# A change to a kernel

A Trainium2 kernel in raw Bass. Each change is traced through the code before it is run; then its result is given, and at the end why.

## The inputs

From the reference program:

~~~python
D_MODEL = 1024
BATCH = 1
SEQ = 2048
DEPTH = 1
DEC_BATCH = 1
DEC_SEQ = 64
PAST_LEN = 128
CHUNK = 64
EPS = 1e-6
NEG_INF = -1e30
MLA_HEADS = 8
MLA_NOPE = 64
MLA_ROPE = 32
MLA_V = 64
Q_LORA = 256
KV_LORA = 128
ROPE_BASE = 10000.0
MLA_SCALE = 1.0 / math.sqrt(MLA_NOPE + MLA_ROPE)
Q_BLOCK = 128
SWA_HEADS = 8
SWA_KV_HEADS = 2
SWA_GROUP = SWA_HEADS // SWA_KV_HEADS
SWA_HEAD_DIM = 64
WINDOW = 128
WIN_CHUNKS = WINDOW // CHUNK
SWA_SCALE = 1.0 / math.sqrt(SWA_HEAD_DIM)
N_BUCKETS = 32
MAX_DISTANCE = 128
D_FF = 2816
CONV_W = 3
MLA_WIDTH = MLA_HEADS * MLA_V
SWA_WIDTH = SWA_HEADS * SWA_HEAD_DIM
SWA_KV_WIDTH = SWA_KV_HEADS * SWA_HEAD_DIM
D_MIX = MLA_WIDTH + SWA_WIDTH
D_IN = Q_LORA + KV_LORA + MLA_ROPE + SWA_WIDTH + 2 * SWA_KV_WIDTH
IN_SPLIT_POINTS = (Q_LORA, Q_LORA + KV_LORA, Q_LORA + KV_LORA + MLA_ROPE,
                   Q_LORA + KV_LORA + MLA_ROPE + SWA_WIDTH,
                   Q_LORA + KV_LORA + MLA_ROPE + SWA_WIDTH + SWA_KV_WIDTH)
def setup_inputs(seed: int = 0) -> dict:
    key = jax.random.key(seed)
    ks = jax.random.split(key, 32)
    f32 = jnp.float32
    def nrm(k, shape, scale):
        return jax.random.normal(k, shape, f32) * scale
    def gain(k, n):
        return 1.0 + 0.05 * jax.random.normal(k, (DEPTH, n), f32)
    return {
        "x_prompt": nrm(ks[0], (BATCH, SEQ, D_MODEL), 1.0),
        "x_sample": nrm(ks[1], (DEC_BATCH, DEC_SEQ, D_MODEL), 1.0),
        "cache_mla_ckv": nrm(ks[2], (DEPTH, DEC_BATCH, PAST_LEN, KV_LORA), 1.0),
        "cache_mla_kpe": nrm(ks[3], (DEPTH, DEC_BATCH, PAST_LEN, MLA_ROPE), 1.0),
        "cache_swa_k": nrm(ks[4], (DEPTH, DEC_BATCH, WINDOW, SWA_KV_HEADS, SWA_HEAD_DIM), 1.0),
        "cache_swa_v": nrm(ks[5], (DEPTH, DEC_BATCH, WINDOW, SWA_KV_HEADS, SWA_HEAD_DIM), 1.0),
        "state_ffn_conv": nrm(ks[6], (DEPTH, DEC_BATCH, CONV_W - 1, 2 * D_FF), 1.0),
        "rel_bias": nrm(ks[7], (N_BUCKETS, SWA_HEADS), 0.2),
        "g_attn_pre": gain(ks[8], D_MODEL),
        "g_attn_post": gain(ks[9], D_MODEL),
        "g_ffn_pre": gain(ks[10], D_MODEL),
        "g_ffn_post": gain(ks[11], D_MODEL),
        "w_in": nrm(ks[12], (DEPTH, D_MODEL, D_IN), D_MODEL ** -0.5),
        "g_q": gain(ks[13], Q_LORA),
        "w_uq": nrm(ks[14], (DEPTH, Q_LORA, MLA_HEADS * (MLA_NOPE + MLA_ROPE)), Q_LORA ** -0.5),
        "g_kv": gain(ks[15], KV_LORA),
        "w_ukv": nrm(ks[16], (DEPTH, KV_LORA, MLA_HEADS * (MLA_NOPE + MLA_V)), KV_LORA ** -0.5),
        "swa_sinks": nrm(ks[17], (DEPTH, SWA_HEADS), 0.5),
        "w_out": nrm(ks[18], (DEPTH, D_MIX, D_MODEL), D_MIX ** -0.5),
        "w_up": nrm(ks[19], (DEPTH, D_MODEL, 2 * D_FF), D_MODEL ** -0.5),
        "conv_w": nrm(ks[20], (DEPTH, CONV_W, 2 * D_FF), CONV_W ** -0.5),
        "conv_b": nrm(ks[21], (DEPTH, 2 * D_FF), 0.01),
        "w_down": nrm(ks[22], (DEPTH, D_FF, D_MODEL), D_FF ** -0.5),
    }
def setup_inputs(seed=0):
    import zlib
    import numpy as np
    out = dict(_drawn_inputs(seed))
    spreads = {}
    factors = {'swa_sinks': 8.0, 'conv_b': 6.622}
    for name, (base, spread) in spreads.items():
        noise = np.random.default_rng([zlib.crc32(name.encode()), seed]).standard_normal(out[name].shape)
        drawn = base * np.exp(spread * noise) if base else spread * noise
        out[name] = __import__('jax').numpy.asarray(drawn.astype(out[name].dtype))
    for name, factor in factors.items():
        out[name] = (out[name] * factor).astype(out[name].dtype)
    return out
~~~

## The kernel

This version passes the check below. Parts that the changes do not touch are left out, as marked.

~~~python
from contextlib import ExitStack
import concourse.bass as bass
from concourse import mybir
ALU = mybir.AluOpType
ACT = mybir.ActivationFunctionType
F32 = mybir.dt.float32
F32R = mybir.dt.float32r
AX_X = mybir.AxisListType.X
P = 128
D_MODEL = 1024
SEQ = 2048
DEC = 64
PAST = 128
# ... lines 14 to 17 left out
NOPE = 64
ROPE = 32
V_DIM = 64
# ... lines 21 to 23 left out
MLA_SCALE = 1.0 / (NOPE + ROPE) ** 0.5
# ... lines 25 to 33 left out
KD = D_MODEL // P
KF = D_FF // P
BLOCKS = 5
TB = 424
TL = TOK - (BLOCKS - 1) * TB
TLP = TL - DEC
HALF = KF // 2
IN_TILES = 10
N_REL = WINDOW + 2 * CHUNK - 1
def project_inputs(nc, d):
    with ExitStack() as ctx:
        def sb(name, shape, dt=F32):
            return ctx.enter_context(nc.sbuf_tensor(name, shape, dt))
        def sem(name):
            return ctx.enter_context(nc.semaphore(name))
        SLOTS = 4
        RAWS = 2
        RING = 4
        NX = 24
        w_raw = sb("pi_w_raw", [P, RAWS, KD, P])
        w_hi = sb("pi_w_hi", [P, SLOTS, KD, P], F32R)
        w_lo = sb("pi_w_lo", [P, SLOTS, KD, P], F32R)
        x_raw = sb("pi_x_raw", [P, KD, TB])
        x_hi = sb("pi_x_hi", [P, 2, KD, TB], F32R)
        x_lo = sb("pi_x_lo", [P, 2, KD, TB], F32R)
        sq = sb("pi_sq", [P, 2, TB])
        zeros = sb("pi_zeros", [P, WINDOW])
        ones = sb("pi_ones", [P, P])
        ss = sb("pi_ss", [P, TB])
        rms = sb("pi_rms", [P, 2, TB])
# ... lines 64 to 70 left out
        gx = sb("pi_gx", [P, KD])
        eps_col = sb("pi_eps", [P, 1])
# ... lines 73 to 77 left out
        old_raw = sb("pi_old_raw", [P, PAST])
        old_hi = sb("pi_old_hi", [P, PAST], F32R)
        old_lo = sb("pi_old_lo", [P, PAST], F32R)
        turn = sb("pi_turn", [P, 2, TB])
        turned = sb("pi_turned", [P, 2, TB])
        ring = sb("pi_ring", [P, RING, 2, 512], F32R)
        acc = ctx.enter_context(nc.psum_tensor("pi_acc", [P, 2, 512], F32))
        st = ctx.enter_context(nc.psum_tensor("pi_st", [P, 2, 512], F32))
# ... lines 86 to 93 stand in the diff
        wx_hi_made = sem("pi_wx_hi_made")
        wx_split = sem("pi_wx_split")
        w_hi_made = sem("pi_w_hi_made")
        w_split = sem("pi_w_split")
        chunk_done = sem("pi_chunk_done")
        acc_free = sem("pi_acc_free")
        x_hi_made = sem("pi_x_hi_made")
        x_split = sem("pi_x_split")
        sq_made = sem("pi_sq_made")
        sq_added = sem("pi_sq_added")
        summed = [sem("pi_summed0"), sem("pi_summed1"), sem("pi_summed2")]
        rms_made = [sem("pi_rms0"), sem("pi_rms1"), sem("pi_rms2")]
# ... lines 106 to 125 left out
        block = ctx.enter_context(nc.Block())
        TILES = IN_TILES * BLOCKS
        def cols(b):
            return TB * b, TB if b < BLOCKS - 1 else TL
        PER = [("nope", i) for i in range(4)] + [("rope", g) for g in range(2)] + \
# ... lines 131 to 137 stand in the diff
            if b > 0:
                for e in after[j]:
                    one(b - 1, e)
        def last_expansions(one):
            for e in range(len(PER)):
                one(BLOCKS - 1, e)
            for e in range(len(OLD)):
                one(BLOCKS, e)
        def item(b, e):
            return PER[e] if b < BLOCKS else OLD[e]
# ... lines 148 to 151 left out
            return 10 * b + e + 1
        def width(b, e):
            kind, _ = item(b, e)
            if kind in ("value", "old value"):
                return (cols(b)[1] // 4 if kind == "value" else PAST), 512
# ... lines 157 to 169 stand in the diff
                if b >= 2:
                    sp.wait_ge(ex_free, bank(b - 2, 6))
                for g in range(4):
                    sp.dma_start(rope[32 * g:32 * g + 32, b % 2, :, 0:n],
                                 d["rope_rows"][:, :, col:col + n]).then_inc(rope_in[b % 2], 16)
            def head_cols(lo, hi):
                return d["w_head"][:, :, lo:hi].rearrange("h p c -> p h c")
            for t in range(RAWS, SLOTS + 1):
                load_w(t)
            sp.wait_ge(made, 2)
            sp.dma_start(d["k_scr"][:, 0:WINDOW], zeros[:, 0:WINDOW]).then_inc(tail_out, 16)
            load_rope(0)
            sp.dma_start(old_raw[:], d["cache_ckv"]).then_inc(old_in, 16)
            def wx(lo, hi):
# ... lines 184 to 196 stand in the diff
                kind, i = item(b, e)
                _, slot, _ = place(b, e)
                rows, n = width(b, e)
                if kind == "rope":
# ... lines 201 to 203 left out
                c0 = cols(b)[0] if b < BLOCKS else TOK
# ... lines 205 to 215 left out
            for b in range(BLOCKS):
                col, n = cols(b)
                last = b == BLOCKS - 1
                for j in range(IN_TILES):
                    g = j % 2
                    t = IN_TILES * b + j
# ... lines 222 to 237 stand in the diff
                        sp.wait_ge(staged, 6 * b + j - 3)
                    if 4 <= j < 8:
                        sp.dma_start(d["q_scr"][j - 4][:, col:col + n], stage[:, g, 0:n]).then_inc(stored[g], 16)
                    if j == 8:
# ... lines 242 to 244 left out
                    if last and j >= 8:
# ... lines 246 to 249 left out
                    if j == 5 and b >= 1 and not last:
                        load_rope(b + 1)
            last_expansions(keep)
            sp.wait_ge(kpe_stored, 16 * BLOCKS)
            sp.wait_ge(ckv_stored, 16 * BLOCKS)
            for g in range(2):
                sp.wait_ge(stored[g], 16 * 3 * BLOCKS)
            total = len(PER) * BLOCKS + len(OLD)
            for s in range(RING):
                sp.wait_ge(ring_out[s], 16 * len(range(s, total, RING)))
# ... lines 260 to 271 stand in the diff
                    act.wait_ge(rstd_made[1], b + 1)
                act.activation(rms[:, min(kind, 1), 0:n], st[:, min(kind, 1), 0:n], ACT.Sqrt, bias=eps_col[:, 0:1],
# ... lines 274 to 283 stand in the diff
                _, slot, uses = place(b, e)
                rows, n = width(b, e)
                if kind in ("value", "old value"):
                    return
                if uses:
                    act.wait_ge(ring_out[slot], 16 * uses)
                if kind == "rope":
                    act.wait_ge(turn_done, 2 * b + i + 1)
                    src = turned[:, i, 0:n]
                else:
# ... lines 294 to 311 stand in the diff
                for j in range(IN_TILES):
                    t = IN_TILES * b + j
                    if t + SLOTS - 1 < TILES and t > 0:
                        w_hi_of(t + SLOTS - 1)
                    if j == 0 and b > 0:
                        root(0, b, n, D_MODEL)
                    if 1 <= j <= KD and not last:
                        x_tile(b + 1, j - 1, 1 - par)
                    if j == 2:
# ... lines 321 to 331 stand in the diff
                            act.wait_ge(ex_done, BANKS * b)
                        for m in range(3):
                            act.wait_ge(lat_done, 3 * b + m + 1)
                            act.activation(lat_hi[:, m, 0:n], lat[:, m, 0:n], ACT.Copy).then_inc(lat_hi_made, 1)
                    expansions(b, j, split_high)
            last_expansions(split_high)
        @block.gpsimd
        def _(pool):
# ... lines 340 to 360 stand in the diff
                dve.wait_ge(x_hi_made, 8 * b + k + 1)
                dve.scalar_tensor_tensor(out=x_lo[:, par, k], in0=x_raw[:, k, 0:TB], scalar=gx[:, k:k + 1],
                                         in1=x_hi[:, par, k].bitcast(F32), op0=ALU.mult,
                                         op1=ALU.subtract).then_inc(x_split, 1)
            def invert(kind, b, n):
                dve.wait_ge(rms_made[kind], b + 1)
                dve.reciprocal(rstd[:, min(kind, 1), 0:n], rms[:, min(kind, 1), 0:n]).then_inc(rstd_made[kind], 1)
                dve.wait_ge(rstd_made[kind], b + 1)
            def rope_low(b, i):
# ... lines 370 to 372 left out
                dve.tensor_tensor(ring[:, slot, 1, 0:w], turned[:, i, 0:w], ring[:, slot, 0, 0:w].bitcast(F32),
                                  ALU.subtract).then_inc(turn_lo, 1)
            def split_low(b, e):
# ... lines 376 to 385 left out
                if kind == "rope":
# ... lines 387 to 391 left out
                    for part in range(2):
                        dve.wait_ge(ex_done, first + part + 1)
                        dve.tensor_tensor(turn[:, part, 0:n], ex[:, (first + part) % 4, 0:n],
                                          rope[:, b % 2, part, 0:n], ALU.mult).then_inc(ex_free, 1)
# ... lines 396 to 401 left out
                dve.wait_ge(ring_hi, highs(b, e))
                dve.tensor_tensor(ring[0:rows, slot, 1, 0:n], ex[0:rows, bank(b, e) % 4, 0:n],
                                  ring[0:rows, slot, 0, 0:n].bitcast(F32), ALU.subtract).then_inc(ex_free, 1)
            def split_low_in_turn(b, e):
# ... lines 406 to 424 stand in the diff
                def product_times_rstd(j, out, sem_, rows=slice(0, P)):
                    dve.wait_ge(chunk_done, IN_TILES * b + j + 1)
                    dve.tensor_tensor(out, acc[rows, j % 2, 0:n], rstd[rows, 0, 0:n], ALU.mult).then_inc(sem_, 1)
                for j in range(IN_TILES):
                    g = j % 2
                    t = IN_TILES * b + j
                    if t + SLOTS - 1 < TILES and t > 0:
                        w_lo_of(t + SLOTS - 1)
                    if j == 0 and b > 0:
                        invert(0, b, n)
                    if j < 2:
                        product_times_rstd(j, lat[:, j, 0:n], acc_free)
                    if 1 <= j <= KD and not last:
                        x_tile(b + 1, j - 1, 1 - par)
# ... lines 439 to 442 left out
                    if j == 3:
                        if b:
                            dve.wait_ge(kpe_stored, 16 * b)
                        product_times_rstd(3, kp[64:P, 0, 0:n], kp_made, slice(64, P))
# ... lines 447 to 455 left out
                                          ALU.add).then_inc(kpe_made, 1)
                    if j >= 4:
                        if 3 * b + (j - 4) // 2:
                            dve.wait_ge(stored[g], 16 * (3 * b + (j - 4) // 2))
# ... lines 460 to 472 stand in the diff
                    if j == 9:
                        for m in range(3):
                            dve.wait_ge(lat_hi_made, 3 * b + m + 1)
                            dve.tensor_tensor(lat_lo[:, m, 0:n], lat[:, m, 0:n], lat_hi[:, m, 0:n].bitcast(F32),
                                              ALU.subtract).then_inc(lat_split, 1)
                    expansions(b, j, split_low_in_turn)
            last_expansions(split_low_in_turn)
        @block.tensor
        def _(pe):
            pe.wait_ge(made, 3)
            def total(kind, parts, n):
                for m, part in enumerate(parts):
                    mm = pe.matmul(st[:, min(kind, 1), 0:n], ones[:], part, start=(m == 0), stop=(m == len(parts) - 1))
                mm.then_inc(summed[kind], 1)
            def three(out, lhs_hi, lhs_lo, rhs_hi, rhs_lo, first=True, last=True):
                pe.matmul(out, lhs_hi, rhs_hi, start=first, stop=False)
                pe.matmul(out, lhs_hi, rhs_lo, start=False, stop=False)
                return pe.matmul(out, lhs_lo, rhs_hi, start=False, stop=last)
            def from_queries(out, at, step, n):
                for m in range(2):
                    mm = three(out, wx_hi[:, at + step * m], wx_lo[:, at + step * m], lat_hi[:, m, 0:n],
                               lat_lo[:, m, 0:n], m == 0, m == 1)
                return mm
            def expand(b, e):
                kind, i = item(b, e)
                rows, n = width(b, e)
                if e == 0:
                    if b == 0:
                        pe.wait_ge(wx_split, 4)
                    if b < BLOCKS:
                        pe.wait_ge(lat_split, 3 * b + 3)
                at = bank(b, e)
                for part in range(2 if kind == "rope" else 1):
                    if at + part >= 4:
                        pe.wait_ge(ex_free, at + part - 3)
                    out = ex[0:rows, (at + part) % 4, 0:n]
                    if kind == "nope":
                        mm = from_queries(out, i, 4, n)
                    elif kind == "rope":
                        mm = from_queries(out, 8 + 4 * part + i, 2, n)
                    elif kind == "key":
                        mm = three(out, wx_hi[:, 16 + i], wx_lo[:, 16 + i], lat_hi[:, 2, 0:n], lat_lo[:, 2, 0:n])
                    elif kind == "old key":
                        mm = three(out, wx_hi[:, 16 + i], wx_lo[:, 16 + i], old_hi[:], old_lo[:])
                    else:
                        vw_hi = wx_hi[:, 20:24].rearrange("p a c -> p (a c)")
                        vw_lo = wx_lo[:, 20:24].rearrange("p a c -> p (a c)")
                        if kind == "value":
                            c = slice(i * rows, (i + 1) * rows)
                            mm = three(out, lat_hi[:, 2, c], lat_lo[:, 2, c], vw_hi, vw_lo)
                        else:
                            mm = three(out, old_hi[:], old_lo[:], vw_hi, vw_lo)
                    mm.then_inc(ex_done, 1)
            for b in range(BLOCKS):
                n, par = cols(b)[1], b % 2
# ... lines 528 to 554 stand in the diff
                    expansions(b, j, expand)
            last_expansions(expand)
def window_attention(nc, d, ahead):
    with ExitStack() as ctx:
        def sb(name, shape, dt=F32):
            return ctx.enter_context(nc.sbuf_tensor(name, shape, dt))
        def sem(name):
            return ctx.enter_context(nc.semaphore(name))
# ... lines 563 to 587 left out
        sc = ctx.enter_context(nc.psum_tensor("wa_sc", [P, 4, 2, W2], F32))
        tr = ctx.enter_context(nc.psum_tensor("wa_tr", [P, 2, 4, P], F32))
        ov = ctx.enter_context(nc.psum_tensor("wa_ov", [P, HEADS, SWA_DIM], F32))
        tt = ctx.enter_context(nc.psum_tensor("wa_tt", [P, 4, P], F32))
        const_in = sem("wa_const_in")
# ... lines 593 to 651 left out
        def _(sp):
            sp.dma_start(ident[:], d["identity"]).then_inc(const_in, 16)
            sp.dma_start(onehot[:], d["onehot"]).then_inc(const_in, 16)
            sp.dma_start(rel[:], d["rel_bias"]).then_inc(const_in, 16)
            sp.dma_start(sink[:], d["sinks"]).then_inc(const_in, 16)
# ... lines 657 to 687 left out
            def store(t, p, n):
                sp.wait_ge(out_copied, t + 3)
                cols = bass.ds(t * P, P) if n == P else slice(SEQ, TOK)
# ... lines 691 to 704 left out
        def _(pool):
# ... lines 706 to 709 left out
            for g in range(2):
                pool.memset(ahead["v"][:, g, :, V_DIM * (1 - g):V_DIM * (2 - g)], 1.0).then_inc(rows_set, 1)
# ... lines 712 to 716 left out
        def _(pe):
            pe.wait_ge(const_in, 64)
# ... lines 719 to 725 left out
            def front(t, p, n):
                keys = W2 if n == P else WINDOW + DEC
                pe.wait_ge(qkv_in[p], 48 * nth(t, p) if n == P else 48 * (NT // 2) + 64)
                for q in range(4):
                    pe.wait_ge(biased, 4 * t + q + 1)
                    for e in range(2):
                        h = 2 * q + e
                        rows = slice(0, 64) if h < SWA_GROUP else slice(64, P)
                        mm = pe.matmul(sc[0:n, q, e, 0:keys], q_t[rows, p, h % 4, 0:n], k_t[rows, p, 0:keys],
                                       start=True, stop=True)
                    mm.then_inc(sc_done, 1)
# ... lines 737 to 745 left out
            def back(t, p, n):
                keys = (P, P if n == P else DEC)
                for g in range(4):
                    pe.wait_ge(exp_done, 8 * t + 2 * g + 2)
                    pe.wait_ge(tr_copied, 4 * t + g + 1)
                    for m in range(4):
                        half = m % 2
                        mm = pe.transpose(tr[0:keys[half], g % 2, m, 0:n],
                                          prob[0:n, p, 2 * g + m // 2, half * P:half * P + keys[half]],
                                          ident[0:n, 0:n])
                    mm.then_inc(tr_done, 1)
# ... lines 757 to 761 left out
            def values(t, p, n, keys, g):
# ... lines 763 to 768 left out
                for m in range(4):
                    h, half = 2 * g + m // 2, m % 2
                    kv = h // SWA_GROUP * SWA_DIM
                    src = ((v[:, 1 - p], v[:, p]) if n == P else (v_cache, v_new))[half]
                    mm = pe.matmul(ov[0:n, h], probT[0:keys[half], g, m, 0:n],
                                   src[0:keys[half], kv:kv + SWA_DIM], start=(half == 0), stop=(half == 1))
                if g == 3:
                    mm.then_inc(ov_done, 1)
            def tail(t, p, n):
# ... lines 778 to 780 left out
                for m in range(4):
                    mm = pe.transpose(tt[:, m, 0:n], out[0:n, p, 2 * m:2 * m + 2].rearrange("p a b -> p (a b)"),
                                      ident[0:n, 0:n])
                mm.then_inc(out_turned, 1)
            walk(pe, front, back, tail)
        @block.scalar
        def _(act):
# ... lines 788 to 799 left out
            def keep_v(t, p, n):
                act.wait_ge(v_turned, t + 1)
                act.activation((v[:, p] if n == P else v_new)[0:n], tt[0:n, 0, :], ACT.Copy).then_inc(v_copied, 1)
            def back(t, p, n):
                for g in range(4):
                    act.wait_ge(tr_done, 4 * t + g + 1)
                    act.activation(probT[:, g], tr[:, g % 2], ACT.Copy).then_inc(tr_copied, 1)
                if n == P:
                    keep_v(t + 1, 1 - p, P if not (isinstance(t, int) and t == NT - 1) else DEC)
            def tail(t, p, n):
                act.wait_ge(out_turned, t + 1)
                act.wait_ge(att_out[p], 16 * nth(t, p))
                act.activation(outT[:, p, :, 0:n], tt[:, :, 0:n], ACT.Copy).then_inc(out_copied, 1)
            def late():
                act.wait_ge(ahead["in"], 32)
                for g in range(2):
                    act.activation(ahead["k"][64:96, g, 0], ahead["kpe"][64:96], ACT.Copy).then_inc(high_made, 1)
            walk(act, front, back, tail, back_first=True, late=late)
        @block.vector
        def _(dve):
            dve.sem_inc(biased, 4)
            dve.sem_inc(normed, 1)
            dve.wait_ge(const_in, 64)
# ... lines 823 to 860 left out
            def late():
                for g in range(2):
                    dve.wait_ge(high_made, g + 1)
                    dve.tensor_tensor(ahead["k"][64:96, g, 1], ahead["kpe"][64:96],
                                      ahead["k"][64:96, g, 0].bitcast(F32), ALU.subtract)
            walk(dve, front, back, tail, late=late)
def latent_attention(nc, d, ahead):
    with ExitStack() as ctx:
        def sb(name, shape, dt=F32):
            return ctx.enter_context(nc.sbuf_tensor(name, shape, dt))
        def sem(name):
            return ctx.enter_context(nc.semaphore(name))
        def psum(name, shape):
            return ctx.enter_context(nc.psum_tensor(name, shape, F32))
        UQ = 512
        QT = UQ // P
        KR = NOPE + ROPE + 1
# ... lines 878 to 885 left out
        part = sb("la_part", [P, 2, QT, 6])
# ... lines 887 to 924 left out
        first_tile = [tiles.index((pos, 0)) for pos in range(len(ORDER))]
        last_tile = [first_tile[pos] + len(key_tiles(u)) - 1 for pos, u in enumerate(ORDER)]
        first_chunk = [chunks.index((pos, 0)) for pos in range(len(ORDER))]
# ... lines 928 to 952 left out
        def out_rows(p):
            return slice(p * V_DIM, (p + 1) * V_DIM)
# ... lines 955 to 957 left out
        def walk(eng, prologue, step, tail):
            prologue()
            def pair(i, last):
                for p in range(2):
                    for s in range(NKT):
                        step(i, p, s, not (last and p == 1))
# ... lines 964 to 1003 left out
        def _(pool):
            for g in range(2):
                pool.memset(part[:, g], LOW).then_inc(prep, 1)
# ... lines 1007 to 1017 left out
        def _(pe):
# ... lines 1019 to 1028 left out
            def max_row(i, p, pos):
# ... lines 1030 to 1032 left out
                for t in range(QT if ORDER[pos] < 4 else 1):
                    mm = pe.transpose(mt[0:1, t * P:(t + 1) * P], top[:, (5 * p + pos) % 2, t:t + 1], ident[:])
                mm.then_inc(mt_done, 1)
            def score_tile(i, p, s):
# ... lines 1037 to 1044 left out
                for term, (a, b) in enumerate(((0, 0), (0, 1), (1, 0))):
                    mm = pe.matmul(out, k[0:KR, p, a, c0:c0 + keys], q[0:KR, p, b, n0 + off:n0 + n],
                                   start=(term == 0), stop=(term == 2))
                mm.then_inc(sc_done, 1)
            def value_tile(i, p, s):
# ... lines 1050 to 1055 left out
                if diag:
                    pe.wait_ge(masked, 2 * len(diagonal) * i + len(diagonal) * p + diagonal.index(s) + 1)
# ... lines 1058 to 1085 left out
        def _(act):
            def row(i, p, pos):
# ... lines 1088 to 1090 left out
                act.activation(q[96:97, p, 0, n0:n0 + n], mt[0:1, 0:n], ACT.Copy, scale=-1.0).then_inc(row_set, 1)
            def exp_tile(i, p, s):
# ... lines 1093 to 1098 left out
                act.activation(prob[0:keys, (NKT * p + s) % RING, off:n], sc[0:keys, s % 3, off:n], ACT.Exp,
                               scale=MLA_SCALE).then_inc(exp_done, 1)
            def keep_output(i, p, pos):
# ... lines 1102 to 1104 left out
                act.activation(raw[:, pos, 0:n], ov[:, (5 * p + pos) % 2, 0:n], ACT.Copy).then_inc(ov_kept, 1)
# ... lines 1106 to 1125 left out
        def _(dve):
            dve.wait_ge(prep, 3)
            def maximum(i, p, pos, m):
# ... lines 1129 to 1134 left out
                op = dve.tensor_reduce(part[0:rows, par, t, slot:slot + 1], sx[0:rows, bank, 0:seen], AX_X, ALU.max)
                if diag:
                    op = dve.tensor_reduce(part[64:P, par, t, 0:1], sx[64:P, bank, seen:n], AX_X, ALU.max)
                op.then_inc(sx_free, 1)
            def maxima(i, p, pos):
# ... lines 1140 to 1142 left out
                dve.tensor_reduce(top[0:rows, par, 0:count], part[0:rows, par, 0:count, 0:slots], AX_X,
                                  ALU.max).then_inc(top_done, 1)
            def invert(i, p, pos, t, n_parts):
                y, n = unit_no(i, p, pos), cols(ORDER[pos])[1]
                if t == 0:
                    ge(dve, normed, y)
                    dve.wait_ge(ov_kept, y + 1)
                span = slice(t * P, min(n, (t + 1) * P))
                op = dve.reciprocal(rec[out_rows(p), span], raw[out_rows(1 - p), pos, span])
                if t == n_parts - 1:
                    op.then_inc(rec_done, 1)
# ... lines 1154 to 1168 left out
            def step(i, p, s, more):
                for pos, m in plan(s, more):
                    maxima_after(*(following(i, p) if pos in OF_NEXT else (i, p)), pos, m)
                for i_, p_, pos, t, n in norms(i, p, s):
                    invert(i_, p_, pos, t, n)
# ... lines 1174 to 1180 left out
def mix_and_ffn(nc, d):
    with ExitStack() as ctx:
        def sb(name, shape, dt=F32):
            return ctx.enter_context(nc.sbuf_tensor(name, shape, dt))
        def sem(name):
            return ctx.enter_context(nc.semaphore(name))
        w_raw = sb("mf_w_raw", [P, 2, HALF, P])
        w_hi = sb("mf_w_hi", [P, 2, HALF, P], F32R)
        w_lo = sb("mf_w_lo", [P, 2, HALF, P], F32R)
# ... lines 1190 to 1203 left out
        sq = sb("mf_sq", [P, 2, TB])
        ss = sb("mf_ss", [P, 2, TB])
        rms = sb("mf_rms", [P, TB])
        rstd = sb("mf_rstd", [P, 2, TB])
        zeros = sb("mf_zeros", [P, TB])
        ones = sb("mf_ones", [P, P])
# ... lines 1210 to 1212 left out
        eps_col = sb("mf_eps", [P, 1])
        acc = ctx.enter_context(nc.psum_tensor("mf_acc", [P, 2, 512], F32))
        st = ctx.enter_context(nc.psum_tensor("mf_st", [P, 512], F32))
        const_in = sem("mf_const_in")
        prep = sem("mf_prep")
        w_in = [sem("mf_w_in0"), sem("mf_w_in1")]
        att_in = sem("mf_att_in")
        att_first = [sem(f"mf_att_first{k}") for k in range(KD // 2)]
        x_in = sem("mf_x_in")
        w_hi_made = sem("mf_w_hi_made")
        w_split = sem("mf_w_split")
        chunk_done = sem("mf_chunk_done")
# ... lines 1225 to 1227 left out
        sq_made = sem("mf_sq_made")
        sq_added = sem("mf_sq_added")
        summed = sem("mf_summed")
        rms_made = sem("mf_rms_made")
# ... lines 1232 to 1271 left out
        def walk(eng, do):
# ... lines 1273 to 1326 left out
            def down_projection(B):
# ... lines 1328 to 1330 left out
                for i in range(KD // 2):
                    for e in range(4):
                        dd, half = e // 2, e % 2
# ... lines 1334 to 1384 left out
        def _(sp):
            def begin():
                sp.dma_start(w_raw[:, 0, 0:KD], d["w_out"][0]).then_inc(w_in[0], 16)
                for k in range(0, KD, 2):
                    sp.dma_start(y[:, k:k + 2, 0:TB], d["att"][:, k:k + 2, 0:TB]).then_inc(att_first[k // 2], 16)
                sp.dma_start(w_raw[:, 1, 0:KD], d["w_out"][1]).then_inc(w_in[1], 16)
                sp.dma_start(eps_col[:], d["eps"]).then_inc(const_in, 16)
                sp.dma_start(gains[:], d["gains"]).then_inc(const_in, 16)
                sp.dma_start(conv_w[:], d["conv_w"]).then_inc(const_in, 16)
                sp.dma_start(conv_b[:], d["conv_b"]).then_inc(const_in, 16)
                sp.dma_start(halo_s[:], d["conv_state"]).then_inc(const_in, 16)
                sp.dma_start(x1[:, 0:KD], d["x"][:, :, 0:TB]).then_inc(x_in, 16)
            def load_att(col, n):
                sp.dma_start(y[:, :, 0:n], d["att"][:, :, bass.ds(col, n)]).then_inc(att_in, 16)
            def look(cp, g, kind, idx):
                sp.wait_ge(w_split, cp + g + 1)
                if kind == "out":
                    sp.dma_start(w_raw[:, g, 0:KD], d["w_out"][bass.ds(2 * idx + g, 1)]
                                 .rearrange("o p k m -> p (o k) m")).then_inc(w_in[g], 16)
                elif kind == "up":
                    sp.dma_start(w_raw[:, g, 0:KD], d["w_up"][bass.ds(2 * idx + g, 1)]
                                 .rearrange("o p k m -> p (o k) m")).then_inc(w_in[g], 16)
                else:
                    sp.dma_start(w_raw[:, g], d["w_down"][2 * idx + g]).then_inc(w_in[g], 16)
# ... lines 1409 to 1411 left out
            def load_next(B, prev):
# ... lines 1413 to 1417 left out
                sp.dma_start(x1[:, bass.ds(B.next.par * KD, KD), 0:B.next.n],
                             d["x"][:, :, bass.ds(B.next.col, B.next.n)]).then_inc(x_in, 16)
            def end(B):
# ... lines 1421 to 1423 left out
                sp.wait_ge(y_made, KD * BLOCKS)
                sp.dma_start(d["y"][:, :, B.col:B.col + B.n], y[:, :, 0:B.n]).then_inc(y_out, 16)
                sp.wait_ge(y_out, 16 * BLOCKS)
# ... lines 1427 to 1429 left out
        def _(pool):
            def begin():
                pool.memset(zeros[:], 0.0).then_inc(prep, 1)
                pool.memset(ones[:], 1.0).then_inc(prep, 1)
                pool.memset(halo[:], 0.0).then_inc(prep, 1)
                pool.wait_ge(prep, 3)
                pool.sem_inc(sq_added, 2)
            def add_square(kind, slot, sqi, n, first, norm):
                if first and not (isinstance(norm, int) and norm == 0):
                    pool.wait_ge(summed, norm)
# ... lines 1440 to 1457 left out
        def _(pe):
            def begin():
                pe.wait_ge(prep, 3)
            def chunk(g, c, t, rhs_hi, rhs_lo, n, count, first, last, wait_k=None):
# ... lines 1462 to 1464 left out
                for k in range(count):
                    if wait_k:
                        wait_k(k)
                    for m, (w, x) in enumerate(((w_hi, rhs_hi), (w_hi, rhs_lo), (w_lo, rhs_hi))):
                        mm = pe.matmul(acc[:, t_bank[0], 0:n], w[:, g, k], x[:, k, 0:n],
# ... lines 1470 to 1482 left out
            def down_mm(B, i, dd, half, c, t):
# ... lines 1484 to 1486 left out
                part = slice(half * HALF, (half + 1) * HALF)
# ... lines 1488 to 1495 left out
        def _(act):
            def w_hi_of(g, load, count):
                act.wait_ge(w_in[g], 16 * load)
                act.activation(w_hi[:, g, 0:count], w_raw[:, g, 0:count], ACT.Copy).then_inc(w_hi_made, 1)
# ... lines 1500 to 1526 left out
            def invert(kind, idx, n):
                act.wait_ge(summed, idx + 1)
                act.activation(rms[:, 0:n], st[:, 0:n], ACT.Sqrt, bias=eps_col[:, 0:1],
                               scale=1.0 / D_MODEL).then_inc(rms_made, 1)
# ... lines 1531 to 1571 left out
        def _(dve):
            def w_lo_of(c, g, count):
                dve.wait_ge(w_hi_made, c + 1)
                dve.tensor_tensor(w_lo[:, g, 0:count], w_raw[:, g, 0:count], w_hi[:, g, 0:count].bitcast(F32),
                                  ALU.subtract).then_inc(w_split, 1)
# ... lines 1577 to 1590 left out
            def invert(kind, idx, n):
                dve.wait_ge(rms_made, idx + 1)
                dve.reciprocal(rstd[:, kind, 0:n], rms[:, 0:n]).then_inc(rstd_made, 1)
                dve.wait_ge(rstd_made, idx + 1)
# ... lines 1595 to 1653 left out
def load_head(sp, d, ahead, i, g):
# ... lines 1655 to 1657 left out
    half = slice(V_DIM * g, V_DIM * (g + 1))
# ... lines 1659 to 1662 left out
    for part in range(2):
# ... lines 1664 to 1667 left out
def encoder_layer(nc, d):
# ... lines 1669 to 1673 left out
    with ExitStack() as ctx:
        ahead = {"in": ctx.enter_context(nc.semaphore("ahead_in")),
                 "head_in": [ctx.enter_context(nc.semaphore(f"ahead_head_in{g}")) for g in range(2)]}
# ... lines 1677 to 1682 left out
def constants():
    import numpy as np
    half = ROPE // 2
# ... lines 1686 to 1738 left out
        "w_in": w_in_tiles,
# ... lines 1740 to 1794 left out
~~~

## The check

Each version is built for the chip and then run in the instruction-level simulator with its race detector on. The run must end, and the outputs must be finite and agree with the reference within bounds. A version can fail by a data race, a semaphore race, a deadlock, NaN or inf, wrong values, a read of memory that it has not written, or a refusal by the build. The simulator fills memory that was never written with NaN and refuses most reads of bytes that still belong to an earlier tile.

## Change 1, to the kernel above

~~~diff
--- before.py
+++ after.py
@@ -86,8 +86,13 @@
         ex = ctx.enter_context(nc.psum_tensor("pi_ex", [P, 4, 512], F32))
         const_in = sem("pi_const_in")
         made = sem("pi_made")
+        table_in = sem("pi_table_in")
         w_in = [sem(f"pi_w_in{s}") for s in range(RAWS)]
         x_in = sem("pi_x_in")
+        x_first = [sem(f"pi_x_first{k}") for k in range(KD // 2)]
+        w_first = [sem("pi_w_first0"), sem("pi_w_first1")]
+        first_sq = sem("pi_first_sq")
+        first_summed = sem("pi_first_summed")
         rope_in = [sem("pi_rope_in0"), sem("pi_rope_in1")]
         wx_in = sem("pi_wx_in")
         old_in = sem("pi_old_in")
@@ -131,7 +136,7 @@
               [("key", i) for i in range(4)] + [("value", c) for c in range(4)]
         OLD = [("old key", i) for i in range(4)] + [("old value", 0)]
         BANKS = 16
-        after = [[0], [1, 2], [3], [4, 5], [6], [7, 8], [9], [10, 11], [12, 13], []]
+        after = [[0, 1], [2, 3], [4], [5, 6], [7], [8, 9], [10, 11], [12, 13], [], []]
         def bank(b, e):
             return BANKS * b + e + max(0, min(e - 4, 2))
         def expansions(b, j, one):
@@ -157,13 +162,17 @@
             return P, (cols(b)[1] if b < BLOCKS else PAST)
         @block.sync
         def _(sp):
+            sp.dma_start(w_raw[:, 0, 0:KD // 2], d["w_in"][0][:, 0:KD // 2]).then_inc(w_first[0], 16)
+            sp.dma_start(x_raw[:, 0:2, 0:TB], d["x"][:, 0:2, 0:TB]).then_inc(x_first[0], 16)
             sp.dma_start(gx[:], d["g_attn_pre"]).then_inc(const_in, 16)
+            sp.dma_start(x_raw[:, 2:4, 0:TB], d["x"][:, 2:4, 0:TB]).then_inc(x_first[1], 16)
+            sp.dma_start(w_raw[:, 0, KD // 2:KD], d["w_in"][0][:, KD // 2:KD]).then_inc(w_first[1], 16)
+            for k in range(4, KD, 2):
+                sp.dma_start(x_raw[:, k:k + 2, 0:TB], d["x"][:, k:k + 2, 0:TB]).then_inc(x_first[k // 2], 16)
+            sp.dma_start(w_raw[:, 1], d["w_in"][1]).then_inc(w_in[1], 16)
             sp.dma_start(glat[:], d["g_lat"]).then_inc(const_in, 16)
-            sp.dma_start(x_raw[:, :, 0:TB], d["x"][:, :, 0:TB]).then_inc(x_in, 16)
-            for t in range(RAWS):
-                sp.dma_start(w_raw[:, t], d["w_in"][t]).then_inc(w_in[t], 16)
             def load_w(t):
-                sp.wait_ge(w_split, t - RAWS + 1)
+                sp.wait_ge(w_split, t - RAWS + 2)
                 sp.dma_start(w_raw[:, t % RAWS], d["w_in"][t % IN_TILES]).then_inc(w_in[t % RAWS], 16)
             def load_rope(b):
                 col, n = cols(b)
@@ -184,13 +193,14 @@
                 return wx_raw[:, lo:hi].rearrange("p a (h c) -> p (a h) c", h=2 if hi - lo == 4 else 4)
             for m in range(2):
                 sp.dma_start(wx(4 * m, 4 * m + 4), head_cols(m * P, m * P + NOPE)).then_inc(wx_in, 16)
-            sp.wait_ge(wx_split, 1)
-            for m in range(2):
-                sp.dma_start(wx(2 * m, 2 * m + 2), head_cols(m * P + NOPE, m * P + NOPE + ROPE)).then_inc(wx_in, 16)
-                sp.dma_start(wx(4 + 2 * m, 6 + 2 * m), head_cols(m * P + NOPE + ROPE, m * P + P)).then_inc(wx_in, 16)
-            sp.wait_ge(wx_split, 2)
-            sp.dma_start(wx(0, 4), head_cols(2 * P, 2 * P + NOPE)).then_inc(wx_in, 16)
-            sp.dma_start(wx(4, 8), head_cols(2 * P + NOPE, 2 * P + NOPE + V_DIM)).then_inc(wx_in, 16)
+            def more_wx(part):
+                sp.wait_ge(wx_split, part)
+                for m in range(2 if part == 1 else 0):
+                    sp.dma_start(wx(2 * m, 2 * m + 2), head_cols(m * P + NOPE, m * P + NOPE + ROPE)).then_inc(wx_in, 16)
+                    sp.dma_start(wx(4 + 2 * m, 6 + 2 * m), head_cols(m * P + NOPE + ROPE, m * P + P)).then_inc(wx_in, 16)
+                if part == 2:
+                    sp.dma_start(wx(0, 4), head_cols(2 * P, 2 * P + NOPE)).then_inc(wx_in, 16)
+                    sp.dma_start(wx(4, 8), head_cols(2 * P + NOPE, 2 * P + NOPE + V_DIM)).then_inc(wx_in, 16)
             sp.dma_start(d["swa_k_s"][:, 0:WINDOW - DEC], d["cache_k"][:, DEC:WINDOW]).then_inc(tail_out, 16)
             sp.dma_start(d["swa_v_s"][:, 0:WINDOW - DEC], d["cache_vT"][:, DEC:WINDOW]).then_inc(tail_out, 16)
             def keep(b, e):
@@ -222,16 +232,20 @@
                     if t + 5 < TILES:
                         load_w(t + 5)
                     if j == 0 and not last:
-                        sp.wait_ge(sq_made, 8 * b + 8)
+                        if b:
+                            sp.wait_ge(sq_made, 8 * b)
+                        else:
+                            sp.wait_ge(first_sq, KD)
                         sp.wait_ge(x_split, 8 * b + 8)
                         sp.dma_start(x_raw[:, :, 0:TB], d["x"][:, :, col + TB:col + 2 * TB]).then_inc(x_in, 16)
-                    if j == 1 and not last:
-                        if b == 0:
-                            load_rope(1)
+                    if b == 0 and j == 1:
+                        load_rope(1)
+                    if b == 0 and j in (4, 6):
+                        more_wx(j // 2 - 1)
                     if j == 4:
                         sp.wait_ge(kpe_made, b + 1)
                         sp.dma_start(d["kpe"][:, col:col + n], kp[64:96, 0, 0:n]).then_inc(kpe_stored, 16)
-                    if j == 6:
+                    if j == 8:
                         sp.wait_ge(lat_done, 3 * b + 3)
                         sp.dma_start(d["ckv"][:, col:col + n], lat[:, 2, 0:n]).then_inc(ckv_stored, 16)
                     if j >= 4:
@@ -260,12 +274,25 @@
             sp.wait_ge(tail_out, 16 * 7)
         @block.scalar
         def _(act):
-            act.wait_ge(const_in, 32)
+            act.wait_ge(made, 3)
+            act.activation(rms[:, 0, 0:1], eps_col[:, 0:1], ACT.Copy).then_inc(table_in, 1)
             def w_hi_of(t):
-                act.wait_ge(w_in[t % RAWS], 16 * (t // RAWS + 1))
+                act.wait_ge(w_in[t % RAWS], 16 * (t // RAWS + t % 2))
                 if t >= SLOTS:
                     act.wait_ge(chunk_done, t - SLOTS + 1)
                 act.activation(w_hi[:, t % SLOTS], w_raw[:, t % RAWS], ACT.Copy).then_inc(w_hi_made, 1)
+            def first_w_hi(half):
+                part = slice(half * KD // 2, (half + 1) * KD // 2)
+                act.wait_ge(w_first[half], 16)
+                act.activation(w_hi[:, 0, part], w_raw[:, 0, part], ACT.Copy).then_inc(w_hi_made, 1)
+            def first_x_tile(k):
+                if k == 0:
+                    act.wait_ge(const_in, 16)
+                act.wait_ge(x_first[k // 2], 16)
+                act.activation(x_hi[:, 0, k], x_raw[:, k, 0:TB], ACT.Copy, scale=gx[:, k:k + 1]).then_inc(x_hi_made, 1)
+                if k >= 2:
+                    act.wait_ge(first_summed, k - 1)
+                act.activation(sq[:, k % 2, 0:TB], x_raw[:, k, 0:TB], ACT.Square).then_inc(first_sq, 1)
             def root(kind, b, n, width):
                 act.wait_ge(summed[kind], b + 1)
                 if kind == 2:
@@ -274,10 +301,12 @@
                                scale=1.0 / width).then_inc(rms_made[kind], 1)
             def x_tile(b, k, par):
                 if k == 0:
-                    act.wait_ge(x_in, 16 * b + 16)
+                    act.wait_ge(x_in, 16 * b)
                 act.activation(x_hi[:, par, k], x_raw[:, k, 0:TB], ACT.Copy, scale=gx[:, k:k + 1]).then_inc(x_hi_made, 1)
-                if k >= 2 or b:
-                    act.wait_ge(sq_added, 7 * b + (max(1, k - 2) if k >= 2 else k - 1))
+                if b == 1 and k < 2:
+                    act.wait_ge(first_summed, KD - 1 + k)
+                else:
+                    act.wait_ge(sq_added, 7 * (b - 1) + (max(1, k - 2) if k >= 2 else k - 1))
                 act.activation(sq[:, k % 2, 0:TB], x_raw[:, k, 0:TB], ACT.Square).then_inc(sq_made, 1)
             def split_high(b, e):
                 kind, i = item(b, e)
@@ -294,18 +323,22 @@
                     act.wait_ge(ex_done, bank(b, e) + 1)
                     src = ex[0:rows, bank(b, e) % 4, 0:n]
                 act.activation(ring[0:rows, slot, 0, 0:n], src, ACT.Copy).then_inc(ring_hi, 1)
-            for t in range(SLOTS - 1):
-                w_hi_of(t)
+            first_w_hi(0)
             for k in range(KD):
-                x_tile(0, k, 0)
-            for s in range(3):
+                first_x_tile(k)
+                if k == 1:
+                    first_w_hi(1)
+                if k == 4:
+                    w_hi_of(1)
+            root(0, 0, TB, D_MODEL)
+            w_hi_of(2)
+            w_hi_of(3)
+            def wx_hi_of(s):
                 act.wait_ge(wx_in, (32, 96, 128)[s])
                 act.activation(wx_hi[:, 8 * s:8 * s + 8], wx_raw[:], ACT.Copy).then_inc(wx_hi_made, 1)
-                if s == 0:
-                    w_hi_of(SLOTS - 1)
-                    root(0, 0, TB, D_MODEL)
-            act.wait_ge(old_in, 16)
-            act.activation(old_hi[:], old_raw[:], ACT.Copy).then_inc(wx_hi_made, 1)
+                if s == 2:
+                    act.wait_ge(old_in, 16)
+                    act.activation(old_hi[:], old_raw[:], ACT.Copy).then_inc(wx_hi_made, 1)
             for b in range(BLOCKS):
                 col, n = cols(b)
                 last, par = b == BLOCKS - 1, b % 2
@@ -321,11 +354,13 @@
                         for m in range(2):
                             act.wait_ge(acc_free, 10 * b + m + 1)
                             act.activation(lat_sq[:, m, 0:n], lat[:, m, 0:n], ACT.Square).then_inc(lat_sq_made, 1)
-                    if j == 4:
+                    if b == 0 and j in (3, 5, 8):
+                        wx_hi_of((3, 5, 8).index(j))
+                    if j == 5:
                         root(1, b, n, Q_LORA)
                         act.wait_ge(acc_free, 10 * b + 3)
                         act.activation(lat_sq[:, 0, 0:n], lat[:, 2, 0:n], ACT.Square).then_inc(lat_sq_made, 1)
-                    if j == 5:
+                    if j == 7:
                         root(2, b, n, KV_LORA)
                     if j == 9:
                         if b:
@@ -340,21 +375,25 @@
             pool.memset(zeros[:], 0.0).then_inc(made, 1)
             pool.memset(ones[:], 1.0).then_inc(made, 1)
             pool.memset(eps_col[:], EPS).then_inc(made, 1)
-            for b in range(BLOCKS):
+            for b in range(1, BLOCKS):
                 n = cols(b)[1]
-                if b:
+                if b > 1:
                     pool.wait_ge(summed[0], b)
                 for k in range(1, KD):
-                    pool.wait_ge(sq_made, 8 * b + k + 1)
+                    pool.wait_ge(sq_made, 8 * (b - 1) + k + 1)
                     if k > 1:
-                        pool.wait_ge(sq_added, 7 * b + k - 1)
+                        pool.wait_ge(sq_added, 7 * (b - 1) + k - 1)
                     pool.tensor_tensor(ss[:, 0:n], sq[:, k % 2, 0:n], sq[:, 0, 0:n] if k == 1 else ss[:, 0:n],
                                        ALU.add).then_inc(sq_added, 1)
         @block.vector
         def _(dve):
-            dve.wait_ge(const_in, 32)
+            def first_w_lo(half):
+                part = slice(half * KD // 2, (half + 1) * KD // 2)
+                dve.wait_ge(w_hi_made, half + 1)
+                dve.tensor_tensor(w_lo[:, 0, part], w_raw[:, 0, part], w_hi[:, 0, part].bitcast(F32),
+                                  ALU.subtract).then_inc(w_split, 1)
             def w_lo_of(t):
-                dve.wait_ge(w_hi_made, t + 1)
+                dve.wait_ge(w_hi_made, t + 2)
                 dve.tensor_tensor(w_lo[:, t % SLOTS], w_raw[:, t % RAWS], w_hi[:, t % SLOTS].bitcast(F32),
                                   ALU.subtract).then_inc(w_split, 1)
             def x_tile(b, k, par):
@@ -406,19 +445,24 @@
                 if b < BLOCKS and e == 6:
                     rope_low(b, 1)
                 split_low(b, e)
-            for t in range(SLOTS - 1):
-                w_lo_of(t)
+            first_w_lo(0)
+            dve.wait_ge(const_in, 16)
             for k in range(KD):
                 x_tile(0, k, 0)
-            for s in range(3):
+                if k == 1:
+                    first_w_lo(1)
+                if k == 4:
+                    w_lo_of(1)
+            invert(0, 0, TB)
+            w_lo_of(2)
+            w_lo_of(3)
+            def wx_lo_of(s):
                 dve.wait_ge(wx_hi_made, s + 1)
                 dve.tensor_tensor(wx_lo[:, 8 * s:8 * s + 8], wx_raw[:], wx_hi[:, 8 * s:8 * s + 8].bitcast(F32),
                                   ALU.subtract).then_inc(wx_split, 1)
-                if s == 0:
-                    w_lo_of(SLOTS - 1)
-                    invert(0, 0, TB)
-            dve.wait_ge(wx_hi_made, 4)
-            dve.tensor_tensor(old_lo[:], old_raw[:], old_hi[:].bitcast(F32), ALU.subtract).then_inc(wx_split, 1)
+                if s == 2:
+                    dve.wait_ge(wx_hi_made, 4)
+                    dve.tensor_tensor(old_lo[:], old_raw[:], old_hi[:].bitcast(F32), ALU.subtract).then_inc(wx_split, 1)
             for b in range(BLOCKS):
                 col, n = cols(b)
                 last, par = b == BLOCKS - 1, b % 2
@@ -460,13 +504,17 @@
                         product_times_rstd(j, stage[:, g, 0:n], staged)
                         dve.wait_ge(staged, 6 * b + j - 3)
                         dve.sem_inc(acc_free, 1)
-                    if j == 4:
+                    if b == 0 and j in (3, 5, 8):
+                        wx_lo_of((3, 5, 8).index(j))
+                    if j == 5:
+                        if b == 0:
+                            dve.wait_ge(const_in, 32)
                         invert(1, b, n)
                         for m in range(2):
                             dve.scalar_tensor_tensor(out=lat[:, m, 0:n], in0=lat[:, m, 0:n], scalar=glat[:, m:m + 1],
                                                      in1=rstd[:, 1, 0:n], op0=ALU.mult,
                                                      op1=ALU.mult).then_inc(lat_done, 1)
-                    if j == 5:
+                    if j == 7:
                         invert(2, b, n)
                         dve.scalar_tensor_tensor(out=lat[:, 2, 0:n], in0=lat[:, 2, 0:n], scalar=glat[:, 2:3],
                                                  in1=rstd[:, 1, 0:n], op0=ALU.mult, op1=ALU.mult).then_inc(lat_done, 1)
@@ -528,27 +576,34 @@
                 for j in range(IN_TILES):
                     t = IN_TILES * b + j
                     g, s = j % 2, t % SLOTS
-                    pe.wait_ge(w_split, t + 1)
+                    if t:
+                        pe.wait_ge(w_split, t + 2)
                     if t >= 2:
                         pe.wait_ge(acc_free, t - 1)
                     for k in range(KD):
+                        if t == 0 and k % (KD // 2) == 0:
+                            pe.wait_ge(w_split, k // (KD // 2) + 1)
                         if j == 0:
                             pe.wait_ge(x_split, 8 * b + k + 1)
                         for m, (w, x) in enumerate(((w_hi, x_hi), (w_hi, x_lo), (w_lo, x_hi))):
                             mm = pe.matmul(acc[:, g, 0:n], w[:, s, k], x[:, par, k, 0:n],
                                            start=(k == 0 and m == 0), stop=(k == KD - 1 and m == 2))
-                    mm.then_inc(chunk_done, 1)
-                    if j == 0:
-                        pe.wait_ge(sq_added, 7 * b + 7)
-                        if b:
-                            pe.wait_ge(rms_made[0], b)
+                        if k == KD - 1:
+                            mm.then_inc(chunk_done, 1)
+                        if t == 0:
+                            pe.wait_ge(first_sq, k + 1)
+                            mm = pe.matmul(st[:, 0, 0:n], ones[:], sq[:, k % 2, 0:n], start=(k == 0), stop=(k == KD - 1))
+                            mm.then_inc(first_summed if k < KD - 1 else summed[0], 1)
+                    if j == 0 and b:
+                        pe.wait_ge(sq_added, 7 * b)
+                        pe.wait_ge(rms_made[0], b)
                         total(0, [ss[:, 0:n]], n)
-                    if j == 3:
+                    if j == 4:
                         pe.wait_ge(lat_sq_made, 3 * b + 2)
                         if b:
                             pe.wait_ge(rms_made[2], b)
                         total(1, [lat_sq[:, 0, 0:n], lat_sq[:, 1, 0:n]], n)
-                    if j == 5:
+                    if j == 6:
                         pe.wait_ge(lat_sq_made, 3 * b + 3)
                         pe.wait_ge(rms_made[1], b + 1)
                         total(2, [lat_sq[:, 0, 0:n]], n)
~~~

### Trace

1. Inventory, in the diff's order.
   - New semaphores: `table_in`, `x_first[0..3]`, `w_first[0..1]`, `first_sq`, `first_summed`.
   - `after` moves expansions one place earlier.
   - The sync queue splits the first loads of `w_raw` slot 0 and `x_raw`, moves `glat` later, and shifts `load_w` to `t - RAWS + 2`.
   - The later `wx` loads become `more_wx`, called at j = 4 and 6. The `x_raw` reload waits on `first_sq`. The `ckv` store moves to j = 8.
   - Scalar gains a write of `rms[:, 0, 0:1]`, `first_w_hi`, `first_x_tile`, new counts in `w_hi_of` and `x_tile`, and `wx_hi_of` at j = 3, 5, 8. Its roots 1 and 2 move to j = 5 and 7.
   - Gpsimd sums squares only from block 1 on.
   - Vector gets the matching low halves, a `const_in` wait of 16, then of 32 at j = 5.
   - Tensor interleaves `ones` × `sq` into `st[:, 0]` during t = 0. Totals 1 and 2 move to j = 4 and 6.

2. Is the weight count consistent? Tile 0 makes two increments of `w_hi_made` and of `w_split`; tile t ends at t + 2. `w_lo_of` waits t + 2 on `w_hi_made`, and tensor waits `w_split` t + 2 for t ≥ 1. `load_w(2)` waits 2 (both halves of tile 0), `load_w(3)` waits 3, `load_w(4)` waits 4. These free slot t % 2 correctly.

3. The `w_in` counts: `16 * (t // RAWS + t % 2)` gives t = 1: 16, t = 2: 16, t = 3: 32, t = 4: 32, t = 49: 400. Slot 0 loses one load to `w_first`, slot 1 keeps its own. The numbers agree with the loads issued.

4. The first x tiles. Scalar fills `sq` slot k % 2 and increments `first_sq`; tensor waits `first_sq` k + 1 and multiplies. For k = 2 scalar waits `first_summed` 1, so the matmul of k = 0 has read slot 0. For k = 7 it waits 6, so the matmul of k = 5 is done. Tensor at k = 4 needs `w_split` 2, which comes from `first_w_lo(1)` after vector's x tile 1; scalar makes its high half after its own k = 1. No cycle arises in this part.

5. PSUM: `acc[:, 0]` and `st[:, 0]` are 2 KiB each (512 fp32) in separate tensors, so their open accumulation groups do not share a bank. The Trainium skill's page on PSUM says a starting matmul clears bits only over its own bank and quadrants. Interleaving is harmless. `ones` and `sq` are both F32 in SBUF, legal operands.

6. Startup continues: the k = 7 square matmul gives `summed[0]` = 1, `root(0, 0, ...)` runs, and `invert(0, 0, TB)` follows. Then `w_hi_of(2)` and `w_hi_of(3)` use loads already released by `w_split` 2 and 3. Sync's `load_w(5)` at j = 0 waits 5, supplied by `w_lo_of(3)`. It then waits `first_sq` 8 and `x_split` 8 and reloads `x_raw` for block 1 with `x_in` = 16. Block 1's `x_tile` waits `16 * b` = 16. Later reloads wait `sq_made` 8b, matching squares counted only from block 1.

7. Is the prologue's `const_in` wait sound? `gx` and `glat` each add 16 with no wait between their issues, and both scalar and vector wait for 16 before reading `gx`. The Trainium skill's DMA page says that two DMAs in flight on one semaphore can jointly fill a count, since completion is counted across engines that finish independently. A count of 16 may thus include `glat` increments. The passing code waited for the full 32. This is a possible semaphore race, and nothing printed between the two issues closes it.

8. Block 1's squares are made during block 0: at b = 0, `if 1 <= j <= KD and not last` calls `x_tile(1, j - 1, ...)`. With b == 1 and k < 2 the wait is `act.wait_ge(first_summed, KD - 1 + k)`.
   - k = 0 (j = 1): waits 7.
   - k = 1 (j = 2): waits 8.
   How high does `first_summed` go? Its only incrementer is `mm.then_inc(first_summed if k < KD - 1 else summed[0], 1)`, under `if t == 0`. For k = 0 to 6 that makes 7 increments; k = 7 goes to `summed[0]`. The name is new in this diff, so no omitted unchanged line can add to it. The value stays 7 and the wait for 8 is never met.

9. What stops then? Scalar is in order, so after block 1's `x_hi` tile 1 it stays on the wait. It has not reached `wx_hi_of(0)` at j = 3, nor `lat_sq` at j = 2, nor `w_hi_of(5)`, issued at j = 2 before or at this point with t + 3 = 5. `lat_sq_made` stays 0, so tensor stops at `pe.wait_ge(lat_sq_made, 3 * b + 2)` at j = 4. Vector stops at block 1's x tile 2, on `x_hi_made`. Sync stops at j = 4, if not earlier, at `more_wx(1)` waiting `wx_split` 1. No engine can release scalar.

10. Remaining places. For k ≥ 2 in block 1, gpsimd's `sq_added` base 7 * (b - 1) = 0 and scalar's waits 1, 1, 2, ... agree; block 2's k = 0 waits 7 + (-1) = 6, which covers the last read of slot 0 (k = 6), and k = 1 waits 7. Total 0 at b waits 7b, matching. The warm-up write to `rms` is followed by `root` on the same engine, which first waits for `summed[0]`, raised only after tensor waited for scalar's later `first_sq` 8; vector reads only after `rms_made`. The moves of roots 1 and 2 keep order: total 1 at j = 4, root at 5, total 2 at 6, root at 7. The `ckv` store at j = 8 follows `lat_done` of j = 7.

11. Weighing. The wait for `first_summed` ≥ 8 against a maximum of 7 hangs on every schedule, early in block 0. The shared `const_in` comes earlier in the program, but it rests on how two DMAs' increments mingle, so it ranks second. The forecast is that the run stops with scalar held at j = 2 of block 0.

Verdict before the run: it deadlocks (chance of passing: 2 in 100).

### Result

The version failed with a semaphore race.

~~~text
SemaphoreRace: Activation (I-457) waits for semaphore $100 pi_const_in >= 16, which can be met by SP (I-54) (incremented it to 16) and also by SP (I-60) (incremented it to 32): on hardware the wait may pass after either.
~~~

## Trying a fix

Step 7 named this race. In the message, I-54 is SP's `gx` load, raising `pi_const_in` to 16, and I-60 is its `glat` load, raising it to 32; Activation's I-457 waits for 16. `glat` needs its own semaphore. Step 8's unreachable `first_summed` count of 8 is mended too.

~~~diff
--- before.py
+++ after.py
@@ -88,4 +88,5 @@
         made = sem("pi_made")
         table_in = sem("pi_table_in")
+        glat_in = sem("pi_glat_in")
         w_in = [sem(f"pi_w_in{s}") for s in range(RAWS)]
         x_in = sem("pi_x_in")
@@ -171,5 +172,5 @@
                 sp.dma_start(x_raw[:, k:k + 2, 0:TB], d["x"][:, k:k + 2, 0:TB]).then_inc(x_first[k // 2], 16)
             sp.dma_start(w_raw[:, 1], d["w_in"][1]).then_inc(w_in[1], 16)
-            sp.dma_start(glat[:], d["g_lat"]).then_inc(const_in, 16)
+            sp.dma_start(glat[:], d["g_lat"]).then_inc(glat_in, 16)
             def load_w(t):
                 sp.wait_ge(w_split, t - RAWS + 2)
@@ -305,5 +306,5 @@
                 act.activation(x_hi[:, par, k], x_raw[:, k, 0:TB], ACT.Copy, scale=gx[:, k:k + 1]).then_inc(x_hi_made, 1)
                 if b == 1 and k < 2:
-                    act.wait_ge(first_summed, KD - 1 + k)
+                    act.wait_ge(first_summed, KD - 1)
                 else:
                     act.wait_ge(sq_added, 7 * (b - 1) + (max(1, k - 2) if k >= 2 else k - 1))
@@ -509,5 +510,5 @@
                     if j == 5:
                         if b == 0:
-                            dve.wait_ge(const_in, 32)
+                            dve.wait_ge(glat_in, 16)
                         invert(1, b, n)
                         for m in range(2):
~~~

Only the `gx` load now raises `const_in`, so 16 means that it landed; vector waits for `glat_in` before it reads `glat`. Seven increments satisfy both `first_summed` waits. The write of `sq` slot 1 in block 1 stays ordered after the k = 7 matmul by `root(0, 0, TB, D_MODEL)`, which waited for `summed[0]`. One more semaphore is a small cost. The moved expansions, and the unwaited warm-up write of `rms`, remain the main risk. Chance of passing: 77 in 100.

The patched version passed the check.

The run confirms that both mends together pass; neither was tested alone, and the patched version was not run on a chip. The patch cures the race, since 16 on `const_in` can now come only from the `gx` load, and vector waits on `glat_in` for the other. It keeps the split loads and their overlap. The `first_summed` wait at k = 1 is now redundant, as the one at k = 0 asks for the same 7.

## Why change 1 failed

A wait must ask for a count that cannot be met without the DMA whose data it protects. By the message's rule, a wait is a semaphore race when either of two unordered increments can meet it. Before the change the waits asked for 32, which both loads together must supply.

The hang has its own rule: a wait may not ask for more than its incrementers supply. `first_summed` stops at 7, because the last square matmul raises `summed[0]` instead.

A chip could be harmed too. The Trainium skill's DMA page says engines finish independently and that DMAs in flight on a shared semaphore can fill a count before the earlier one has landed. Some partitions of `gx` could then be read stale (not run).

The trace in hindsight. Step 7 found this race, but called it only possible, and step 11 ranked it below the hang. It was assumed that the detector needs a mingled count to occur. Two unordered increments under a wait for 16 are enough, and that wait stands in scalar's prologue, before the block 0 loop where the hang would arise.

Step 8's arithmetic stands, but no run reported that hang: the first stopped at the race, and the patched version mends both.

Step 9 is wrong twice. At j = 2 `w_hi_of(5)` comes before the blocked wait, so it is issued. Vector would stop at j = 3 in `w_lo_of(6)`, which needs `w_hi_made` 8 against 7 made, before it reaches x tile 2. Its place for sync is loose as well: sync would stop at j = 3 in `load_w(8)`, which waits for `w_split` 8 against 7 made, before `more_wx(1)`.

To carry over. When a wait asks for less than all the increments on its semaphore, as when a change lowers it from the full count of several DMAs to the share of one, check each increment that it does not count. If one is ordered neither after the wait nor after the increments that the wait counts, and with it the wait can be met before all the counted ones have landed, the wait is a semaphore race wherever the increments normally land, and it outranks a hang that lies later in the program.
